# A change to a kernel

A Trainium2 kernel in Tile. Each change is traced through the code before it is run; then its result is given, and at the end why.

## The inputs

From the reference program:

~~~python
D_MODEL = 1024
BATCH = 1
SEQ = 256
DEPTH = 2
GRID_W = 64
CTX_LEN = 256
CONV_DIM = 512
CONV_WIDTH = 31
NA_HEADS = 8
NA_HEAD_DIM = 64
NA_DIM = NA_HEADS * NA_HEAD_DIM
NA_KH_MAX = 8
NA_KW = 16
C_HEADS = 16
C_KV_HEADS = 4
C_GROUP = C_HEADS // C_KV_HEADS
C_HEAD_DIM = 64
C_WINDOW = 128
C_BLOCK = 128
ROPE_BASE = 10000.0
N_GROUPS = 4
EXPERTS_PER_GROUP = 4
N_EXPERTS = N_GROUPS * EXPERTS_PER_GROUP
TOP_K = 2
D_EXPERT = 256
LN_EPS = 1e-5
NEG_INF = -1e30
kernel_name = 'hybrid_conv_natten_swa_hmoe_dit'
_drawn_inputs = setup_inputs
def setup_inputs(seed: int = 0) -> dict:
    key = jax.random.key(seed)
    ks = iter(jax.random.split(key, 32))
    f32 = jnp.float32
    n_even = (DEPTH + 1) // 2
    n_odd = DEPTH // 2
    beta = (8.0 * DEPTH) ** -0.25
    ab_cols = 2 * CONV_DIM + 3 * NA_DIM
    gqa_cols = (C_HEADS + 2 * C_KV_HEADS) * C_HEAD_DIM
    def nrm(shape, scale):
        return jax.random.normal(next(ks), shape, f32) * scale
    return {
        'x': nrm((BATCH, SEQ, D_MODEL), 1.0),
        'c': nrm((BATCH, D_MODEL), 1.0),
        'ctx': nrm((BATCH, CTX_LEN, D_MODEL), 1.0),
        'c_ctx': nrm((D_MODEL,), 1.0),
        'ada_w': nrm((DEPTH, D_MODEL, 6 * D_MODEL), 0.5 * D_MODEL ** -0.5),
        'ada_b': nrm((DEPTH, 6 * D_MODEL), 0.02),
        'ln_g': 1.0 + nrm((DEPTH, 2, D_MODEL), 0.02),
        'ln_b': nrm((DEPTH, 2, D_MODEL), 0.02),
        'ab_w_in': nrm((n_even, D_MODEL, ab_cols), D_MODEL ** -0.5),
        'ab_b_in': nrm((n_even, ab_cols), 0.02),
        'conv_w': nrm((n_even, CONV_WIDTH, CONV_DIM), CONV_WIDTH ** -0.5),
        'conv_b': nrm((n_even, CONV_DIM), 0.02),
        'conv_ln_g': 1.0 + nrm((n_even, CONV_DIM), 0.02),
        'conv_ln_b': nrm((n_even, CONV_DIM), 0.02),
        'na_rpb': nrm((n_even, NA_HEADS, 2 * NA_KH_MAX - 1, 2 * NA_KW - 1), 0.1),
        'ab_w_out': nrm((n_even, CONV_DIM + NA_DIM, D_MODEL), beta * (CONV_DIM + NA_DIM) ** -0.5),
        'ab_b_out': nrm((n_even, D_MODEL), 0.02),
        'gqa_w_in': nrm((n_odd, D_MODEL, gqa_cols), D_MODEL ** -0.5),
        'gqa_sink': nrm((n_odd, C_HEADS), 0.5),
        'gqa_w_out': nrm((n_odd, C_HEADS * C_HEAD_DIM, D_MODEL), beta * (C_HEADS * C_HEAD_DIM) ** -0.5),
        'router_group': nrm((DEPTH, D_MODEL, N_GROUPS), D_MODEL ** -0.5),
        'router_expert': nrm((DEPTH, D_MODEL, N_EXPERTS), D_MODEL ** -0.5),
        'exp_w_gate': nrm((DEPTH, N_EXPERTS, D_MODEL, D_EXPERT), D_MODEL ** -0.5),
        'exp_w_up': nrm((DEPTH, N_EXPERTS, D_MODEL, D_EXPERT), D_MODEL ** -0.5),
        'exp_w_down': nrm((DEPTH, N_EXPERTS, D_EXPERT, D_MODEL), beta * D_EXPERT ** -0.5),
    }
def setup_inputs(seed=0):
    import zlib
    import numpy as np
    out = dict(_drawn_inputs(seed))
    spreads = {}
    factors = {'ctx': 5.114,
     'ada_b': 6.403,
     'ab_b_in': 8.0,
     'conv_b': 8.0,
     'conv_ln_g': 52.905,
     'conv_ln_b': 51.701,
     'na_rpb': 64.0,
     'ab_b_out': 8.0,
     'gqa_sink': 64.0}
    for name, (base, spread) in spreads.items():
        noise = np.random.default_rng([zlib.crc32(name.encode()), seed]).standard_normal(out[name].shape)
        drawn = base * np.exp(spread * noise) if base else spread * noise
        out[name] = jnp.asarray(drawn.astype(out[name].dtype))
    for name, factor in factors.items():
        out[name] = (out[name] * factor).astype(out[name].dtype)
    return out
~~~

## The kernel

This version passes the check below. Parts that the changes do not touch are left out, as marked.

~~~python
from contextlib import ExitStack, contextmanager
from itertools import chain
import numpy as np
import concourse.bass as bass
import concourse.bacc as bacc
import concourse.tile as tile
from concourse import mybir
from concourse.bass_utils import run_bass_kernel_spmd
F32 = mybir.dt.float32
F32R = mybir.dt.float32r
BF = mybir.dt.bfloat16
I32 = mybir.dt.int32
AF = mybir.ActivationFunctionType
OP = mybir.AluOpType
# ... lines 15 to 40 left out
TAIL0 = 2
# ... lines 42 to 59 left out
    after = {}
# ... lines 61 to 102 left out
def plan1():
# ... lines 104 to 110 left out
    at = {}
    for x, c in ORDER1:
        at[x, c] = n
# ... lines 114 to 124 left out
    for u, e in enumerate(map(experts, UNITS)):
# ... lines 126 to 130 left out
        for f in range(2):
            lo = ("DVE", .6) if u == N - 1 else ("POOL", 1.25)
# ... lines 133 to 169 left out
    at = {}
    for x, c in ORDER0:
        at[x, c] = n
# ... lines 173 to 217 left out
class Kern:
    def __init__(self, ctx, tc, d, out):
        self.tc, self.nc, self.d, self.out = tc, tc.nc, d, out
        self.C = ctx.enter_context(tc.tile_pool(name="consts", bufs=1))
# ... lines 222 to 230 left out
        self.tiles = {}
        self.issued = 0
        self.after = {}
# ... lines 234 to 237 left out
        self.wq = []
        self.limit = 1 << 30
        self.W = None
# ... lines 241 to 250 left out
        self.W = old
# ... lines 252 to 292 left out
    def take(self, i=None):
        t, self.held = self.tiles.pop(min(self.tiles) if i is None else i)
        return t
    def release(self, held=None):
        held = held or self.held
        if self.lent or held[0] is self.raw:
            self.free.append(held)
        self.pump()
    def part(self, name):
        self.turn[name] ^= 1
        return self.wsp.tile([128, 2048], F32R, name=f"{name}{self.turn[name]}")
    def split(self, pool=False, n=1, bufs=None, low=False):
        w = self.take()
        h, l = bufs or (self.part("wh"), self.part("wl"))
        for i in range(n):
            s = slice(i * 2048 // n, (i + 1) * 2048 // n)
            if pool:
                self.nc.gpsimd.tensor_scalar(h[:, s], w[:, s], 1.0, 0.0, op0=OP.mult, op1=OP.add)
            else:
                self.nc.scalar.copy(h[:, s], w[:, s])
            (self.nc.gpsimd if pool or low else self.nc.vector).tensor_tensor(l[:, s], w[:, s], h[:, s].bitcast(F32), op=OP.subtract)
        self.release()
        return h, l
    def split_steps(self, n):
        w, held = self.take(), self.held
# ... lines 318 to 336 left out
    def pv(self):
        return self.ps.tile([128, 512], F32, name="pv", bufs=1)
    def aux(self):
        return self.ps.tile([128, 512], F32, name="aux", bufs=1)
# ... lines 341 to 344 left out
    def rowload(self, pool, name, src, n, bufs=1):
# ... lines 346 to 348 left out
    def load_consts(self):
# ... lines 350 to 358 left out
        self.ident = self.cb[:, C_ID:C_ID + 128]
# ... lines 360 to 366 left out
        self.rout = P.tile([128, 2, 8, 32], F32, name="rout")
# ... lines 368 to 431 left out
    def row_mod(self, p, g, j0, c, h):
        r = 32 * (j0 + h) + c
        self.nc.tensor.matmul(p, self.ident[:, r:r + 1].to_broadcast([128, 128]), self.adar[g], start=True, stop=True)
# ... lines 435 to 452 left out
    def table(self, f):
        self.nc.scalar.activation(self.C.tile([128, 1], F32, name="tab"), self.ident[:, 0:1], f)
    def transposes(self, src, k0, p=None):
        p = self.tp() if p is None else p
        for k in range(4):
            self.nc.tensor.transpose(p[:, k * 128:(k + 1) * 128], src[:, (k0 + k) * 128:(k0 + k + 1) * 128], self.ident)
        return p
    def hl_from(self, h, l, src, bias=None):
        if bias is None:
            self.nc.scalar.copy(h, src)
            self.nc.vector.tensor_tensor(l, src, h.bitcast(F32), op=OP.subtract)
        else:
            self.nc.scalar.activation(h, src, AF.Identity, bias=bias)
            self.nc.vector.scalar_tensor_tensor(l, src, bias, h.bitcast(F32), op0=OP.add, op1=OP.subtract)
    def inproj0(self, M, bo):
        nc, d, W = self.nc, self.d, self.W
# ... lines 469 to 485 left out
        w, held = self.take(), self.held
        nxt = self.part("wh"), self.part("wl")
        def cut(i):
            s = slice(i * 512, i * 512 + 512)
            nc.scalar.copy(nxt[0][:, s], w[:, s])
            nc.gpsimd.tensor_tensor(nxt[1][:, s], w[:, s], nxt[0][:, s].bitcast(F32), op=OP.subtract)
        lo = None
        for kt in range(8):
# ... lines 494 to 499 left out
            nc.scalar.copy(uh[:, kt], u)
            if lo:
                lo()
            lo = lambda kt=kt, u=u: nc.vector.tensor_tensor(ul[:, kt], u, uh[:, kt].bitcast(F32), op=OP.subtract)
        lo()
        self.release(held)
# ... lines 506 to 509 left out
        def conv(i):
# ... lines 511 to 516 left out
            for t in range(31):
                self.bgq.append(lambda t=t: tap(t))
# ... lines 519 to 533 left out
        parts = [nxt, self.split()]
        for c in range(8):
# ... lines 536 to 541 left out
            if c == 0:
# ... lines 543 to 546 left out
                nc.scalar.dma_start(self.rout, d["rout"])
# ... lines 548 to 552 left out
            parts.append(self.split())
            self.bg(TAPS_IN[c])
        pv = [self.mm() for _ in range(4)]
        for half in range(2):
            w = parts[8 + half]
            for t in range(4):
                for k in range(4):
                    kt = half * 4 + k
                    sl, ts = slice(k * 512, k * 512 + 512), slice(t * 128, t * 128 + 128)
                    self.mm3(pv[t], (uh[:, kt, ts], ul[:, kt, ts]), (w[0][:, sl], w[1][:, sl]), kt == 0, kt == 7)
            self.ada(ADA_IN[8 + half])
            self.bg(TAPS_IN[8 + half])
        for t in range(4):
            nc.scalar.copy(v[:, t, :], pv[t])
        return qT, kT, v, acc
    def attend(self, jobs, scores, vap, out, pa=None, sinks=None, hook=None):
        nc, W = self.nc, self.W
        S, P, T, R = {}, {}, {}, {}
# ... lines 571 to 573 left out
        def exps(i):
# ... lines 575 to 580 left out
            P[i] = pa[i % 4] if pa else W.tile([128, 512], F32, name="pexp", bufs=5)
# ... lines 582 to 591 left out
        def flip(i):
# ... lines 593 to 595 left out
            for k in range(nk // 128):
                nc.tensor.transpose(t[:, k * 128:(k + 1) * 128], p[:, k * 128:(k + 1) * 128], self.ident)
            T[i] = W.tile([128, 512], F32, name="pT", bufs=4)
            nc.scalar.copy(T[i][:, :nk], t[:, :nk])
        def pv(j):
            nk = jobs[j][2]
            po = self.pv()
            for k in range(nk // 128):
                for s in range(2):
                    nc.tensor.matmul(po[64 * s:64 * s + 64, :128], vap(jobs[j + s], k),
                                     T[j + s][:, k * 128:(k + 1) * 128], start=(k == 0),
                                     stop=(k == nk // 128 - 1), skip_group_check=True)
            del T[j], T[j + 1]
            return lambda: out(jobs[j], po)
        for i in range(n + 5):
# ... lines 611 to 621 left out
            if i % 2 and 0 <= i - 5 < n:
                done = pv(i - 5)
# ... lines 624 to 627 left out
    def attn0(self, M, bo, qT, kT, v, acc):
        nc, d, W = self.nc, self.d, self.W
# ... lines 630 to 634 left out
        def load_rp():
            hp = len(rp)
            rp.append(ra[:, hp % 2])
# ... lines 638 to 665 left out
        def hook(i):
            if i in WO_AT0:
                wo.append(self.split_steps(8))
# ... lines 669 to 675 left out
            if i > 32:
                banks.append(self.mm())
                nc.scalar.copy(banks[-1], bo[:, 0:512])
# ... lines 679 to 683 left out
        def cstats(t):
            p = self.tp()
            for i in range(4):
                nc.tensor.transpose(p[:, i * 128:(i + 1) * 128], acc[:, i, t // 2, t % 2 * 128:t % 2 * 128 + 128],
                                    self.ident)
# ... lines 689 to 691 left out
            nc.scalar.copy(cn[t], p)
            nc.vector.bn_stats(cst[:, t], p)
            nc.vector.bn_aggr(cmv[:, t], cst[:, t])
        def conv_ln():
# ... lines 696 to 704 left out
            for i in range(4):
                p = self.tp()
                for t in range(4):
                    nc.tensor.transpose(p[:, t * 128:(t + 1) * 128], cn[t][:, i * 128:(i + 1) * 128], self.ident)
# ... lines 709 to 712 left out
        for t in range(4):
            self.bgq.append(lambda t=t: cstats(t))
# ... lines 715 to 718 left out
    def outproj(self, l, cath, catl, tiles, order, base, hook=None, bias=None, banks=None):
        nc, T = self.nc, len(tiles)
        st, ends = {}, {}
        def bank(h):
            p = self.mm()
            if bias is not None:
                nc.scalar.copy(p, bias[:, h * 512:h * 512 + 512])
# ... lines 726 to 759 left out
        for n, g in enumerate(order[:2]):
            w = self.wq.pop(0)
# ... lines 762 to 768 left out
            if n == 0:
                self.wq.append(self.split())
                self.wq.append(self.split(bufs=[self.area(i, [2048], F32R) for i in ((0, 1) if l else (0, 2))], low=l == 0))
        name = {x: f"{x}{i}" for x, i in self.turn.items()}
        if l == 0:
            *steps, td, lg = self.tokens(tiles)
        else:
            self.lend_parts(len(self.stream), *(f"{x}{i ^ 1}" for x, i in self.turn.items()))
# ... lines 777 to 779 left out
        w = self.wq
        self.wq = []
# ... lines 782 to 814 left out
        if l:
            assert self.issued == self.at1[LENT1]
            self.free.append((self.hl, "H1", self.issued + 1))
# ... lines 818 to 823 left out
        parts = [*name.values(), *(f"{x}{i}" for x, i in self.turn.items())]
# ... lines 825 to 844 left out
    def logits(self, p, w, x):
        for kt in range(8):
            j = 32 * (kt % 4)
            self.nc.tensor.matmul(p[j:j + 32, :x(kt).shape[1]], w[:, kt], x(kt), start=(kt < 4), stop=(kt > 3),
                                  skip_group_check=True)
    def four(self, p):
        return p[:, 128:256].rearrange("p (j n) -> p n j", j=4)[:, 0:20]
    def tokens1(self):
        nc, W, P = self.nc, self.W, self.nc.gpsimd
        gb = self.affine(1)
        lg = self.C.tile([128, 2, 20], F32, name="lg")
        R = W.tile([128, 512], F32, name="pexp", bufs=5)
        R, self.lgt = R[:, :256].rearrange("p (k n) -> p k n", k=8), R[:, 256:].rearrange("p (t n) -> p t n", t=2)
        nc.vector.tensor_tensor(R, self.rout[:, 1], gb[:, 0, :, 1:2].to_broadcast([128, 8, 32]), op=OP.mult)
        td = [[], []]
        q = self.pv()
        self.logits(q, self.rout[:, 1], lambda kt: gb[:, 1, kt, 1:2])
# ... lines 862 to 868 left out
        def token(E, t, h):
            n = self.nt(2 + t)
            s = slice(h * 512, h * 512 + 512)
            x[t, h] = self.C.tile([128, 512], F32, name=("rope", "ada4")[h]) if t else W.tile([128, 512], F32, name="pexp", bufs=5)
# ... lines 873 to 879 left out
        def whole(t):
            nc.vector.tensor_scalar(lT[t], q[t][:, :128], cv, None, op0=OP.add)
            nc.tensor.transpose(q[t][:, 128:256], lT[t], self.ident)
# ... lines 883 to 885 left out
        def high(t, h):
            s = slice(h * 512, h * 512 + 512)
            nc.scalar.copy(td[0][t][:, s], x[t, h])
        def low(t, h):
            s = slice(h * 512, h * 512 + 512)
            nc.vector.tensor_tensor(td[1][t][:, s], x[t, h], td[0][t][:, s].bitcast(F32), op=OP.subtract)
        def first():
            p = turn(0)
            for h in range(2):
                nc.scalar.copy(x[0][h], p[h])
            for h in range(2):
                list(token(P, 0, h))
            q.append(self.pv())
            logits(0)
            self.m5p = [self.row_mod(self.mm(), 4, 2, 1, h) for h in range(2)]
        def second():
# ... lines 902 to 909 left out
            for h in range(2):
                nc.scalar.copy(x[1][h], p[h])
# ... lines 912 to 916 left out
            q.append(self.aux())
# ... lines 918 to 927 left out
        return first, second, td, lg
    def rows_1(self):
        nc, P = self.nc, self.nc.gpsimd
        self.gb1 = self.area(4, [2, 1024])
        for i, name in enumerate(("ln_g", "ln_b")):
# ... lines 933 to 935 left out
        for h in range(2):
            s = slice(h * 512, h * 512 + 512)
            x = self.W.tile([128, 512], F32, name="pexp", bufs=5)
# ... lines 939 to 942 left out
    def tokens(self, tiles):
        nc, C = self.nc, self.C
# ... lines 945 to 947 left out
        tT = self.part("wh").bitcast(F32).rearrange("p (a k n) -> p a k n", a=2, k=8)
        td = self.dram.tile([T * 128, 1024], F32, name="td")
        tr = self.part("wl").bitcast(F32).rearrange("p (a n) -> p a n", a=2)
# ... lines 951 to 964 left out
        def back(t):
            x = tT[:, t % 2]
            p = self.pv()
            self.logits(p, self.rout[:, l], lambda kt: x[:, kt])
            yield
            lT = self.W.tile([128, 512], F32, name="pT", bufs=4)[:, :128]
            nc.scalar.copy(lT, p[:, :128])
            q = [self.mm(), self.mm()]
            for h in range(2):
                for k in range(4):
                    nc.tensor.transpose(q[h][:, k * 128:(k + 1) * 128], x[:, 4 * h + k], self.ident)
                if h == 0:
                    nc.tensor.transpose(p[:, 128:256], lT, self.ident)
            tt = tr[:, t % 2]
            def copies():
                nc.scalar.copy(tt[:, 0:512], q[0])
                (nc.scalar.copy if t > 1 else nc.vector.tensor_copy)(tt[:, 512:1024], q[1])
# ... lines 982 to 1019 left out
    def front(self, lg, O, M, T):
        nc, V, tl = self.nc, self.nc.vector, self.small
        pr = self.pv()
        nc.tensor.matmul(pr[:, :T * 16], self.tri, M.rearrange("p t e -> p (t e)"), start=True, stop=False,
                         skip_group_check=True)
        for t in range(T - 1):
            n = T - 1 - t
            nc.tensor.matmul(pr[:, (t + 1) * 16:T * 16].rearrange("p (t e) -> p t e", e=16), self.ones,
                             M[:, t:t + 1, :].to_broadcast([128, n, 16]), start=False, stop=(t == T - 2),
                             skip_group_check=True)
        for t in range(T):
            nc.tensor.matmul(pr[:, 128:144], self.ones, M[:, t], start=(t == 0), stop=(t == T - 1),
                             skip_group_check=True)
        R = pr[:, :T * 16].rearrange("p (t e) -> p t e", e=16)
        def weights():
# ... lines 1035 to 1038 left out
            V.tensor_tensor(dg, g4, gm[:, :, None].to_broadcast([128, T, 4]), op=OP.subtract)
# ... lines 1040 to 1044 left out
            V.tensor_tensor(ew, el[:, 1], el[:, 0], op=OP.subtract)
# ... lines 1046 to 1049 left out
            wt = tl("wt", [2, T])
            V.scalar_tensor_tensor(wt[:, 0], ew, 1.0, gp, op0=OP.add, op1=OP.mult)
            V.reciprocal(wt[:, 0], wt[:, 0])
            V.tensor_tensor(wt[:, 1], wt[:, 0], ew, op=OP.mult)
            yield wt
        weights = weights()
        return R, pr[:, 128:144], lambda: next(weights)
    def rank_key(self, pcnt, R, M, T, tl, key0):
# ... lines 1058 to 1066 left out
        V.tensor_tensor(c2, by(key, 0), by(key, 1), op=OP.is_gt)
        V.reduce_sum(posn, c2, axis=AX.X)
        V.tensor_tensor(c2, by(posn, 0), by(e16, 1), op=OP.is_equal)
        V.tensor_tensor(c2, c2, by(e16, 0), op=OP.mult)
        V.reduce_sum(perm, c2, axis=AX.X)
        V.tensor_copy(pi, perm)
        def room(tab):
# ... lines 1074 to 1079 left out
            V.tensor_tensor(left, cnt, left, op=OP.subtract)
# ... lines 1081 to 1089 left out
    def route(self, lg):
        nc, W, C, V = self.nc, self.W, self.C, self.nc.vector
# ... lines 1092 to 1100 left out
        rt = dict(idx=idx, dst=dst, O=O, cs=tl("cs", [E]))
# ... lines 1102 to 1105 left out
        def make(s, mask, n):
            for k in range(2):
                nc.scalar.mul(B[:, k, 0, :, :n], mask[:, k], cb[:, C_PID:C_PID + 1])
                V.tensor_tensor(B[:, k, 1, :, :n], mask[:, k], tau[:, :, None].to_broadcast([128, T, n]), op=OP.mult)
                nc.scalar.copy(B[:, k, 3, :, :n], mask[:, k])
                if k:
                    nc.scalar.copy(B[:, k, 2, :, :n], mask[:, k])
# ... lines 1113 to 1128 left out
        def late():
# ... lines 1130 to 1157 left out
            rt["wt"] = weights()
# ... lines 1159 to 1177 left out
    def gate_up(self, p, x, w, k):
        n = len(w)
        for kt in (2 * k, 2 * k + 1):
            for j, w_j in enumerate(w):
                r = slice(128 // n * j, 128 // n * (j + 1))
                self.nc.tensor.matmul(p[r], x(kt)[:, r], w_j[:, kt % 4 * 512:kt % 4 * 512 + 512], start=(kt == 0),
                                      stop=(kt == 7), skip_group_check=True)
    def h_t(self, h, p):
        for k in range(2):
            self.nc.tensor.transpose(p[:, k * 128:(k + 1) * 128], h[:, k * 128:(k + 1) * 128], self.ident)
        yield
        hT = self.W.tile([128, 2, 128], F32, name="hT", bufs=2)
        self.nc.scalar.copy(hT, p[:, :256].rearrange("p (k s) -> p k s", k=2))
        yield hT
    def down(self, p, hT, w, f):
        n = len(w)
        for k in range(2):
            o = k * 1024 + f * 512
            for j, w_j in enumerate(w):
                s = slice(128 // n * j, 128 // n * (j + 1))
                self.nc.tensor.matmul(p[s], hT[:, k, s], w_j[:, o:o + 512], start=(k == 0), stop=(k == 1),
                                      skip_group_check=True)
    def moe(self, td, rt, m5base, m5rows, consts):
        nc, W, V = self.nc, self.W, self.nc.vector
        S, N = 512, len(UNITS0)
# ... lines 1203 to 1206 left out
        def chunks(d, u, c):
            e = UNITS0[u]
            for x in experts(e):
                if (x, c) not in d:
                    d[x, c] = self.take(self.at0[x, c]), self.held
            w = [d[x, c][0] for x in e]
            def give():
                for x in experts(e):
                    if last(x)(u):
                        self.release(d.pop((x, c))[1])
# ... lines 1217 to 1223 left out
        def tr(u, h):
# ... lines 1225 to 1228 left out
            (V.tensor_copy if h else nc.scalar.copy)(X[u][:, 4 * h:4 * h + 4], p)
            yield
        def mm(u, k):
            if k == 0:
                P[u] = self.pv() if u % 2 else self.aux()
# ... lines 1234 to 1245 left out
            for x in self.h_t(hs.pop(u), self.mm()):
                hT[u] = x
                yield
        def rows(u):
            ys[u] = m5rows(rt["cs"][:, u:u + 1], self.last[u][0] if u in self.last else None)
            yield
        def down(u, f):
            w, give = chunks(dw, u, 2)
            p = self.mm()
            self.down(p, hT[u], w, f)
            if f:
                give()
            yield
            if u == N - 1:
                end.append(p)
                if f == 0:
# ... lines 1262 to 1271 stand in the diff
                V.tensor_tensor(ys[u][:, s], p, ys[u][:, s], op=OP.mult)
            yield
        def scatter(u):
            self.scatter(yd, ys.pop(u), rt["dst"][:, u:u + 1], S, st)
            yield
        def turn(u):
            (b, held), o = self.borrow(), W.tile([128, 2, 4, 128], F32, name="rgb")
            self.last[u] = b[:, :1024], b[:, 1024:1536], held
            slot, mask = rt["last"]
            w = self.C.tile([128, 2, 4], F32, name="wlast")
            V.tensor_tensor(w, rt["wt"], mask[:, :, :, u], op=OP.mult)
            for k in range(2):
                for t in range(4):
                    i = V.tensor_scalar(o[:, k, t], self.cb[:, C_IOTA:C_IOTA + 128], slot[:, k, t:t + 1], w[:, k, t:t + 1],
# ... lines 1286 to 1291 stand in the diff
                self.limit = self.end0
                self.pump()
            yield
            p = self.mm()
            for t in range(4):
                for k in range(2):
                    nc.tensor.matmul(p[:, t * 128:t * 128 + 128], o[:, k, t], self.ident, start=(k == 0), stop=(k == 1),
                                     skip_group_check=True)
            yield
            nc.scalar.copy(self.last[u][1], p)
            yield
        def loads(t):
            self.join_load(yd, t)
            if t in (1, 3):
                self.limit = self.end0 + (2 if t > 1 else 1)
                self.pump()
# ... lines 1308 to 1330 left out
    def scatter(self, yd, y, dst, S, st=None):
        i = self.nc.gpsimd.indirect_dma_start(out=yd[:, :], out_offset=bass.IndirectOffsetOnAxis(ap=dst, axis=0),
                                              in_=y, in_offset=None, bounds_check=2 * S - 1, oob_is_err=False)
        if st is not None:
            for o in st:
                self.tc.declare_no_dep(i.ins, o.ins, reason="rows of other tokens")
            st.append(i)
    def overflow(self, T, S, td, rt, m5rows):
        nc, tc, W, V = self.nc, self.tc, self.W, self.nc.vector
        some = nc.values_load(rt["xi"][0:1, 16:17], min_val=0, max_val=16 * T)
        with tc.If(some > 0):
            for e in range(16):
                n = nc.values_load(rt["xi"][0:1, e:e + 1], min_val=0, max_val=T)
                with tc.If(n > 0):
                    ws = [r[0].tile([128, 2048], F32, name=r[1]) for r in self.free[:3]]
                    for i, w in enumerate(ws):
# ... lines 1347 to 1349 left out
                    wt = W.tile([128, 2, T], F32, name="ovw")
                    V.tensor_tensor(wt, rt["wt"], rt["O"][:, :, :, e], op=OP.mult)
                    V.tensor_tensor(wt[:, 0], wt[:, 0], wt[:, 1], op=OP.add)
                    with tc.For_i(0, n, 1):
                        V.tensor_scalar(ov, ov, -128.0, None, op0=OP.add)
                        p = self.pv()
# ... lines 1356 to 1364 left out
                        for h in range(2):
                            nc.scalar.copy(x[:, 4 * h:4 * h + 4], self.transposes(xg, 4 * h).rearrange("p (k s) -> p k s", k=4))
                        V.tensor_scalar(f[:, 0], f[:, 0], 256.0, None, op0=OP.is_ge)
                        p = self.aux()
# ... lines 1369 to 1373 left out
                        *_, hT = self.h_t(sl, self.pv())
# ... lines 1375 to 1382 left out
                        for t in range(T):
                            V.tensor_scalar(c[:, 0, t], self.cb[:, C_IOTA:C_IOTA + 128], ov[:, t:t + 1], wt[:, 0, t:t + 1],
                                            op0=OP.is_equal, op1=OP.mult)
                            nc.tensor.transpose(p[:, t * 128:t * 128 + 128], c[:, 0, t], self.ident)
                        nc.scalar.copy(c[:, 1], p.rearrange("p (t n) -> p t n", t=T))
# ... lines 1388 to 1394 left out
        W, V = self.W, self.nc.vector
# ... lines 1396 to 1403 left out
    def route1(self, lg, m5):
        nc, W, V = self.nc, self.W, self.nc.vector
# ... lines 1406 to 1410 left out
        for h in range(2):
            nc.scalar.copy(m5[:, h * 512:h * 512 + 512], self.m5p[h])
        tw = tl("tw", [T, 16, 2])
        nc.gpsimd.tensor_copy(tw[:, :, :, 0], cb[:, C_TOK:C_TOK + 2][:, :, None].to_broadcast([128, T, 16]))
        def onehot(a, b):
            G = self.C.tile([128, T, 256], F32R, name="rout")
# ... lines 1417 to 1457 left out
        V.tensor_tensor(pg, pos.rearrange("p k t -> p (k t)")[:, :, None].to_broadcast([128, 2 * T, 4]),
                        cb[:, C_G4:C_G4 + 4][:, None].to_broadcast([128, 2 * T, 4]), op=OP.subtract)
        def slots(g):
            return onehot(*([pg[:, k * T + t, g:g + 1] for t in range(T)] for k in range(2)))
        wt = weights()
        V.tensor_tensor(tmp[:, 0], is_p, wt[:, :, :, None].to_broadcast([128, 2, T, 16]), op=OP.mult)
        V.tensor_tensor(tw[:, :, :, 1], tmp[:, 0, 0], tmp[:, 0, 1], op=OP.add)
        tb = tl("tb", [len(UNITS), 2])
        rt = dict(slots=slots, O=O, tok=tb[:, :, 0], w=tb[:, :, 1], wt=wt)
        def table(G, u):
            p = self.tp()
            n, o = len(UNITS[u]), 128 * (u % 2)
            for j, e in enumerate(UNITS[u]):
                r = slice(128 // n * j, 128 // n * (j + 1))
                for t in range(T):
                    nc.tensor.matmul(p[r, 0:2], G[:, t, o + r.start:o + r.stop].bitcast(F32), tw[:, t, e], start=(t == 0),
                                     stop=(t == T - 1), skip_group_check=True)
            return p
        def copy(p, u):
            V.tensor_copy(tb[:, u], p[:, 0:2])
        def rest():
            rt["Rs"], rt["xi"] = room(cb[:, C_TAB + 16:C_TAB + 32])
        rt.update(table=table, copy=copy, rest=rest)
# ... lines 1481 to 1487 left out
    def moe1(self, td, route, m5):
        nc, W, V = self.nc, self.W, self.nc.vector
        iota = self.cb[:, C_IOTA + 1:C_IOTA + 257]
        acc = [[self.mm() for f in range(2)] for t in range(2)]
        X = [self.hl.tile([128, 8, 256], F32, name="H0")]
        N = len(UNITS)
        G = {0: next(route)}
        def rows(g, kt):
            n = min(256, 128 * (N - 2 * g))
            p = self.fetch(td, G[g], kt, n)
            if (g, kt) == (1, 0):
                X.append(self.hl.tile([128, 8, 256], F32, name="H1"))
            yield
            (nc.vector.tensor_copy if kt % 2 and g else nc.scalar.copy)(X[g % 2][:, kt, :n], p)
# ... lines 1502 to 1505 left out
        rt = next(route)
        self.table(AF.Silu)
        P, gu, hs, hT, dw, Cs, ys, gb = {}, {}, {}, {}, {}, {}, {}, []
        def mm(u, k):
            e = experts(UNITS[u])
            if k == 0:
                P[u] = self.aux()
            if k % 2 == 0:
                gu[u] = {x: (self.take(self.at1[x, k // 2]), self.held) for x in e}
            o = 128 * (u % 2)
            self.gate_up(P[u], lambda kt: X[u // 2 % 2][:, kt, o:o + 128], [gu[u][x][0] for x in UNITS[u]], k)
            if k % 2:
                for _, held in gu.pop(u).values():
                    self.release(held)
            yield
        def act(u):
            sl = W.tile([128, 256], F32, name="sl", bufs=2)
            nc.scalar.activation(sl, P[u][:, 0:256], AF.Silu)
            if u == N - 1:
                assert self.issued == len(self.stream)
                r = self.free.pop(0)
                gb.append(r[0].tile([128, 2, 1024], F32, name=r[1]))
                for i, name in enumerate(("ln_g", "ln_b")):
# ... lines 1529 to 1535 left out
        def h_t(u):
            for x in self.h_t(hs.pop(u), self.pv()):
# ... lines 1538 to 1540 left out
            Cs[u] = W.tile([128, 256], F32R, name="C", bufs=2)
            V.tensor_scalar(Cs[u], iota, rt["tok"][:, u:u + 1], None, op0=OP.is_equal)
            yield
        def down(u, f):
            if f == 0:
                dw[u] = {x: (self.take(self.at1[x, 2]), self.held) for x in experts(UNITS[u])}
            p = self.aux() if (u, f) == (N - 1, 1) else self.pv()
            self.down(p, hT[u], [dw[u][x][0] for x in UNITS[u]], f)
            if f:
                for _, held in dw.pop(u).values():
                    self.release(held)
# ... lines 1552 to 1556 left out
            hi = W.tile([128, 512], F32R, name="yh", bufs=2)
            nc.scalar.copy(hi, y)
            yield
            lo = W.tile([128, 512], F32R, name="yl", bufs=2)
            (V if u == N - 1 else nc.gpsimd).tensor_tensor(lo, y, hi.bitcast(F32), op=OP.subtract)
            ys[u, f] = hi, lo
            yield
        def comb(u, f):
            for i, y in enumerate(ys[u, f]):
                for t in range(2):
                    nc.tensor.matmul(acc[t][f], Cs[u][:, t * 128:t * 128 + 128], y, start=False,
                                     stop=(u == N - 1 and i == 1), skip_group_check=True)
            del ys[u, f]
            yield
# ... lines 1571 to 1573 left out
        def table(u):
            p = rt["table"](G[u // 2], u)
            yield
            rt["copy"](p, u)
# ... lines 1578 to 1591 left out
        kinds = dict(mm=mm, act=act, hT=h_t, C=onehot, down=down, comb=comb, slots=slots, table=table, rows=rows, rest=rest,
# ... lines 1593 to 1601 left out
    def overflow1(self, td, rt, m5, acc, end):
        nc, tc, W, V = self.nc, self.tc, self.W, self.nc.vector
        T = 2
        iota = self.cb[:, C_IOTA:C_IOTA + 256]
        some = nc.values_load(rt["xi"][0:1, 16:17], min_val=0, max_val=32)
        with tc.If(some > 0):
            for e in range(16):
                n = nc.values_load(rt["xi"][0:1, e:e + 1], min_val=0, max_val=2)
                with tc.If(n > 0):
                    ws = [r[0].tile([128, 2048], F32, name=r[1]) for r in self.free[:3]]
                    for i, w in enumerate(ws):
# ... lines 1613 to 1618 left out
                    V.tensor_tensor(we[:, :, 1], rt["O"][:, 0, :, e], rt["wt"][:, 0], op=OP.mult)
                    V.tensor_tensor(wk, rt["O"][:, 1, :, e], rt["wt"][:, 1], op=OP.mult)
                    V.tensor_tensor(we[:, :, 1], we[:, :, 1], wk, op=OP.add)
                    with tc.For_i(0, n, 1):
                        V.tensor_scalar(ov, ov, -128.0, None, op0=OP.add)
                        G = self.C.tile([128, T, 256], F32R, name="rout")
                        for t in range(T):
                            V.tensor_scalar(G[:, t, :128], iota[:, :128], ov[:, t:t + 1], None, op0=OP.is_equal)
                        X = self.hl.tile([128, 8, 256], F32, name="H0")
                        for kt in range(8):
                            (nc.scalar.copy if kt % 2 else V.tensor_copy)(X[:, kt, :128], self.fetch(td, G, kt, 128))
                        tb = self.pv()
# ... lines 1631 to 1634 left out
                        p = self.aux()
# ... lines 1636 to 1641 left out
                        *_, h = self.h_t(sl, self.pv())
                        C = W.tile([128, 256], F32R, name="C", bufs=2).bitcast(F32)
                        V.tensor_scalar(C, self.cb[:, C_IOTA + 1:C_IOTA + 257], tw[:, 0:1], None, op0=OP.is_equal)
                        for f in range(2):
# ... lines 1646 to 1651 left out
                            for t in range(T):
                                nc.tensor.matmul(acc[t][f], C[:, t * 128:t * 128 + 128], y, start=False, stop=True,
                                                 skip_group_check=True)
            end()
    def resid(self, l, tiles):
        nc = self.nc
        x = {}
        def load(h):
            x[h] = self.W.tile([128, 2, 512], F32, name="rgb")
            for i, name in enumerate(("ln_g", "ln_b")):
                a = self.d[name][l, 0, h * 512:h * 512 + 512]
                (nc.scalar if h else nc.gpsimd).dma_start(x[h][:, i], bass.AP(tensor=a.tensor, offset=a.offset, ap=[[0, 128], [1, 512]]))
        def step(h, row, first):
            if first:
# ... lines 1666 to 1670 left out
        for h in range(2):
            o += [lambda h=h, i=i, row=r: step(h, row, i == 0) for i, (_, r, _) in enumerate(tiles)]
            if h == 0:
                o.append(lambda: load(1))
        return o
    def join_load(self, yd, t):
        if t == 0:
            self.zs = {}
        self.zs[t] = z, _ = self.borrow()
        v = yd.rearrange("(k s) n -> s k n", k=2)
        for k in range(2):
            self.nc.sync.dma_start(z[:, k * 1024:(k + 1) * 1024], v[t * 128:(t + 1) * 128, k])
    def join_first(self, t, wt, pool):
        n, z, w = self.nt(t), self.zs[t][0][:, 0:1024], wt[:, 0, t:t + 1]
        if pool:
            self.nc.gpsimd.tensor_scalar(z, z, w, 0.0, op0=OP.mult, op1=OP.add)
            self.nc.gpsimd.tensor_tensor(n, n, z, op=OP.add)
        else:
            self.nc.vector.scalar_tensor_tensor(n, z, w, n, op0=OP.mult, op1=OP.add)
# ... lines 1690 to 1701 stand in the diff
        snk = self.rowload(C, "snk", self.d["sink"], 16)
        yield
        sng = C.tile([128, 16], F32, name="sng")
        nc.vector.tensor_scalar(sng, snk, -1.0, None, op0=OP.mult)
        mk = [C.tile([128, 128], BF, name=f"mk{i}") for i in range(2)]
        idb = C.tile([128, 128], BF, name="idb")
        nc.vector.tensor_copy(idb, self.ident)
        for i, o in enumerate((C_MA, C_MB)):
            nc.vector.tensor_copy(mk[i], self.cb[:, o:o + 128])
        self.sink = snk, sng, mk, idb
        yield
    def affine1(self):
        nc = self.nc
        self.gbu = gb = self.C.tile([128, 2, 8, 2], F32, name="gbt")
        for i in range(2):
            v = self.lnc[:, 0, 1, i]
            nc.vector.tensor_tensor(gb[:, i], self.mods[1][:, 1], v[:, :, None].to_broadcast([128, 8, 2]), op=OP.mult)
        nc.vector.tensor_tensor(gb[:, 1], gb[:, 1], self.mods[1][:, 0], op=OP.add)
    def u1(self, wt):
        nc, W = self.nc, self.W
# ... lines 1722 to 1737 left out
        def half(t, h):
            c, ts = t // 2, slice(t * 128, t * 128 + 128)
            p = self.transposes(self.nt(t), 4 * h)
            f = W.tile([128, 512], F32, name="pT", bufs=4).rearrange("p (k n) -> p k n", k=4)
            for k in range(4):
                kt = 4 * h + k
                q, a, b = p[:, k * 128:(k + 1) * 128], gb[:, 0, kt, c:c + 1], gb[:, 1, kt, c:c + 1]
                if t == 3 and h:
                    nc.vector.tensor_scalar(f[:, k], q, a, b, op0=OP.mult, op1=OP.add)
                else:
                    nc.scalar.activation(f[:, k], q, AF.Identity, bias=b, scale=a)
            yield
            hi = self.uh[h][:, :, ts]
            if t > 1:
                nc.gpsimd.tensor_scalar(hi, f, 1.0, 0.0, op0=OP.mult, op1=OP.add)
            else:
                nc.scalar.copy(hi, f)
            yield
            nc.vector.tensor_tensor(self.ul[h][:, :, ts], f, hi.bitcast(F32), op=OP.subtract)
# ... lines 1757 to 1774 stand in the diff
            next(a)
            if t < 3:
                rs = sums(t + 1)
            next(a)
            if t < 3:
# ... lines 1780 to 1791 stand in the diff
                next(b)
            if t:
                yield t - 1
        for *_, held in self.last.values():
            self.release(held)
        yield 3
        for held in self.held1:
            self.release(held)
    def inproj1(self, u1):
        nc, W, d = self.nc, self.W, self.d
        cos, sin = self.rope[:, 0], self.rope[:, 1]
        rpm = self.cb[:, C_RPM:C_RPM + 128]
        lat = slice(256, 512)
        v = self.area(4, [4, 256])
        def rope(dst, src, t2=None):
# ... lines 1807 to 1814 left out
        w = self.wq.pop(0)
        for t in u1:
# ... lines 1817 to 1823 left out
            nc.scalar.copy(v[:, t, :], p[:, :256])
# ... lines 1825 to 1831 left out
        def k_finish(i, s):
            r = W.tile([128, 512], F32, name="pT", bufs=4)[:, :256]
            list(rope(r, s[:, 256:512]))
            for gl in range(2):
                g = 2 * i + gl
                q, o = slice(64 * gl, 64 * gl + 64), slice(64 - 64 * gl, 128 - 64 * gl)
                for src, ks in ((s[q, 0:256], slice(0, 256)), (r[q], lat)):
                    nc.scalar.copy(kh[q, g, ks], src)
                    nc.scalar.copy(kh[o, g, ks], src)
                    for dst in (q, o):
                        nc.vector.tensor_tensor(kl[dst, g, ks], src, kh[q, g, ks].bitcast(F32), op=OP.subtract)
        def q_finish(i, s, r=None, t2=None):
            r = W.tile([128, 512], F32, name="pT", bufs=4)[:, :256] if r is None else r
            yield from rope(r, s, t2)
            for e in range(2):
                nc.scalar.copy(q2[i // 4][64 * e:64 * e + 64, i % 4, e], r[64 * e:64 * e + 64])
            yield
            for e in range(2):
                q, o = slice(64 * e, 64 * e + 64), slice(64 - 64 * e, 128 - 64 * e)
                z = q2[i // 4][:, i % 4, e]
                nc.vector.tensor_tensor(z[o], r[q], z[q].bitcast(F32), op=OP.subtract)
# ... lines 1853 to 1856 left out
        nxt = self.wq.pop(0)
        self.table(AF.Exp)
        steps = []
        for h in range(2):
            hs = slice(h * 512, h * 512 + 512)
            gb = self.nt(h).rearrange("p (i n) -> p i n", i=2)
            for i, name in enumerate(("ln_g", "ln_b")):
                a = d[name][0, 1, hs]
                nc.scalar.dma_start(gb[:, i], bass.AP(tensor=a.tensor, offset=a.offset, ap=[[0, 128], [1, 512]]))
            steps.append(lambda gb=gb: nc.gpsimd.tensor_scalar(gb, gb, ALPHA, 0.0, op0=OP.mult, op1=OP.add))
            for row in (2, 3):
                n = self.nt(row)[:, hs]
                for x, op in ((gb[:, 0], OP.mult), (gb[:, 1], OP.add)):
                    steps.append(lambda n=n, x=x, op=op: nc.gpsimd.tensor_tensor(n, n, x, op=op))
        pend, ends = None, []
        for c in range(5):
            w = nxt
            if c < 4:
                nxt = self.split(n=4)
            for e in range(2):
                i = 2 * (c - 1) + e
                p = proj(w, e * 128, slice(0, 512) if c == 0 else lat)
                if c < 4:
                    s = W.tile([128, 512], F32, name="pexp", bufs=5)
# ... lines 1881 to 1897 left out
                else:
                    ends.append(q_finish(i, s, r, t2))
        assert not steps
        return q2, kh, kl, v, chain(*ends)
    def attn1(self, q2, kh, kl, v, ends, m2):
        nc, W, d = self.nc, self.W, self.d
# ... lines 1904 to 1907 left out
        def scores(j):
# ... lines 1909 to 1912 left out
            nc.tensor.matmul(p, q, kh[:, g], start=True, stop=False, skip_group_check=True)
            nc.tensor.matmul(p, q, kl[:, g], start=False, stop=False, skip_group_check=True)
            o = 384 if qt == 0 else 256
            nc.tensor.matmul(p[:, o:o + 128], idb, mk[qt], start=False, stop=True, skip_group_check=True)
# ... lines 1917 to 1925 left out
        def hook(i):
# ... lines 1927 to 1930 left out
            if i in WO_AT:
                wo.append(self.split_steps(8))
# ... lines 1933 to 1936 left out
            if i >= 22:
                self.ada_flush()
                g, r = self.rows1
                for o, a, j, k in ((m2, 3, 0, 22), (g, 4, 0, 26), (r, 3, 2, 30)):
                    if i in (k, k + 2):
                        self.bcast_mod(o, a, j, 1, self.aux, 1.0 if o is g else None, [(i - k) // 2])
# ... lines 1943 to 1975 left out
    def mix1(self):
        nc, V = self.nc, self.nc.vector
        with self.phase("m1a"):
            a = self.inproj1(self.u1(self.rts[0]["wt"]))
# ... lines 1980 to 1991 left out
    def run(self):
# ... lines 1993 to 1996 left out
        def exp0(base):
# ... lines 1998 to 2002 left out
            for e, c in ORDER0:
                self.at0[e, c] = base + len(o)
                o.append(chunk(e, c))
            return o
        def exp1(base):
# ... lines 2008 to 2012 left out
            for e, c in ORDER1:
                self.at1[e, c] = base + len(o)
                o.append(chunk(e, c))
# ... lines 2016 to 2018 left out
        for i in range(10):
            st += ada[na:na + ADA_IN[i]]
            if i < 8:
                st.append(d["w0"][i + 2])
            na += ADA_IN[i]
        wo = [d["wo0"][i] for i in (1, 0, 2, 3)]
        for i in range(32):
            if i in WO_AT0:
                st.append(wo.pop(0))
# ... lines 2028 to 2035 left out
        for i, n in enumerate(ADA_IN1):
# ... lines 2037 to 2039 left out
        for i in range(32):
            if i in WO_AT:
                st.append(wo.pop(0))
# ... lines 2043 to 2055 left out
        with self.phase("e0") as W:
# ... lines 2057 to 2062 left out
            for h in range(2):
                a, b = (self.ident[:, r:r + 1] for r in (32 * (2 + h), 32 * (2 + h) + 1))
                nc.gpsimd.tensor_copy(one[:, h:h + 1], a)
                nc.gpsimd.tensor_tensor(one[:, 2 + h:3 + h], b, a, op=OP.subtract)
            def m5base(i):
# ... lines 2068 to 2071 left out
                nc.scalar.copy(o[:, h * 512:(h + 1) * 512], p)
# ... lines 2073 to 2079 left out
            w, held = self.take(), self.held
            b = [self.borrow(F32R, False) for _ in range(2)]
            (hi, lo), self.held1 = (t for t, _ in b), [r for _, r in b]
            nc.scalar.copy(hi, w)
            def split():
                nc.gpsimd.tensor_tensor(lo, w, hi.bitcast(F32), op=OP.subtract)
                self.release(held)
            self.wq, self.split1 = [(hi, lo)], split
            self.recall()
        with self.mixer():
            td, lg = self.mix1()
            with self.phase("e1") as W:
# ... lines 2092 to 2105 left out
                def centre(t, f):
                    s = slice(f * 512, f * 512 + 512)
                    V.scalar_tensor_tensor(self.nt(2 + t)[:, s], acc[t][f], mv[:, t, 0:1], gb[:, 0, s], op0=OP.subtract, op1=OP.mult)
# ... lines 2109 to 2131 left out
def _const_blob():
# ... lines 2133 to 2136 left out
    part = (i // 32) * 32 + (i % 32 + 16) % 32
    c[part, C_RPM + i] = 1.0
# ... lines 2139 to 2152 left out
    for l, o in enumerate((C_KEY, C_KEY1)):
# ... lines 2154 to 2157 left out
    for u, e in enumerate(UNITS):
# ... lines 2159 to 2162 left out
    for u, e in reversed(list(enumerate(UNITS0))):
        for j, x in reversed(list(enumerate(e))):
# ... lines 2165 to 2188 left out
def kernel(**inputs):
    a = {k: np.asarray(v) for k, v in inputs.items()}
# ... lines 2191 to 2200 left out
    rout = np.concatenate([a["router_group"], a["router_expert"], np.zeros((2, 1024, 12), f)], 2)
    gu = np.concatenate([a["exp_w_gate"], a["exp_w_up"]], 3).reshape(2, 16, 8, 128, 512).transpose(0, 1, 3, 2, 4)
    dn = a["exp_w_down"].reshape(2, 16, 2, 128, 1024).transpose(0, 1, 3, 2, 4)
    ins = dict(
# ... lines 2205 to 2207 left out
        rpb=_rpb_tiles(a["na_rpb"][0]), rout=rout.reshape(2, 8, 128, 32).transpose(2, 0, 1, 3),
# ... lines 2209 to 2213 left out
    ins = {k: np.ascontiguousarray(v, dtype=f) for k, v in ins.items()}
    nc = bacc.Bacc("TRN2", target_bir_lowering=False, num_devices=1)
    d = {k: nc.dram_tensor(k, v.shape, F32, kind="ExternalInput").ap() for k, v in ins.items()}
# ... lines 2217 to 2220 left out
~~~

## The check

Each version is built for the chip and then run in the instruction-level simulator with its race detector on. The run must end, and the outputs must be finite and agree with the reference within bounds. A version can fail by a data race, a semaphore race, a deadlock, NaN or inf, wrong values, a read of memory that it has not written, or a refusal by the build. The simulator fills memory that was never written with NaN and refuses most reads of bytes that still belong to an earlier tile. Tile gives a tile its slot at its first write; tiles of one tag take their slots in the order in which the code first writes them, while other ready work may be reordered; a deadlock over slots is found when the kernel is built. The race detector takes semaphore waits and drains, with what follows from them, as order. Queue order serves between TensorE's matmuls and transposes, except in the row-tile case below; on another engine it does not order a compute instruction's write after an earlier compute instruction's read, whatever the distance. It also counts as data races, when nothing orders them, two engines on one PSUM bank and 32-partition quadrant, reads included; two matmuls from different row tiles of one tiling mode into one bank and quadrant; and two Pool instructions in which different Q7 cores both read or both write the same 16 partitions, the cores being counted from each operand's start partition. A wait on an engine's compute instruction covers its earlier compute instructions. Most reads of SBUF or PSUM bytes last written under another tensor's name are refused, padding included.

## Change 1, to the kernel above

~~~diff
--- before.py
+++ after.py
@@ -1262,10 +1262,10 @@
                     yield
                     return
                 self.first = [self.mm() for h in range(2)]
+                self.join(0, self.first)
                 for i in range(TAIL0 - 1):
                     self.comb(0, i, self.first)
                 self.overflow(4, S, td, rt, m5rows)
-                self.join_first(0, rt["wt"], False)
                 self.join_first(1, rt["wt"], True)
             for f, p in enumerate(end) if u == N - 1 else ((f, p),):
                 s = slice(f * 512, f * 512 + 512)
@@ -1286,6 +1286,8 @@
                                         op0=OP.is_equal, op1=OP.mult)
             if u == N - 2:
                 self.affine1()
+                self.joins = {}
+                self.join_weights(W.tile([128, 2, 128], F32, name="diag"), ((0, 0), (0, 1)), rt["wt"])
             if u == N - 1:
                 for k in range(1, 3):
                     self.after[self.end0 - k] = i.ins.name
@@ -1690,12 +1692,22 @@
     def comb(self, t, i, p):
         y, c, _ = list(self.last.values())[i]
         for h in range(2):
-            self.nc.tensor.matmul(p[h], c[:, t * 128:t * 128 + 128], y[:, h * 512:h * 512 + 512], start=(i == 0),
-                                  stop=(i == TAIL0 - 1), skip_group_check=True)
+            self.nc.tensor.matmul(p[h], c[:, t * 128:t * 128 + 128], y[:, h * 512:h * 512 + 512],
+                                  start=(i == 0 and t not in self.joins), stop=(i == TAIL0 - 1), skip_group_check=True)
         return p
+    def join_weights(self, d, which, wt):
+        for i, (t, k) in enumerate(which):
+            self.nc.vector.tensor_scalar(d[:, i], self.ident, wt[:, k, t:t + 1], None, op0=OP.mult)
+            self.joins.setdefault(t, []).append((k, d[:, i]))
+    def join(self, t, p):
+        for i, (k, x) in enumerate(self.joins[t]):
+            for h in range(2):
+                o = k * 1024 + h * 512
+                self.nc.tensor.matmul(p[h], x, self.zs[t][0][:, o:o + 512], start=(i == 0), stop=False, skip_group_check=True)
     def join_second(self, t, wt):
         n, (z, held) = self.nt(t), self.zs.pop(t)
-        self.nc.vector.scalar_tensor_tensor(n, z[:, 1024:2048], wt[:, 1, t:t + 1], n, op0=OP.mult, op1=OP.add)
+        if t not in self.joins:
+            self.nc.vector.scalar_tensor_tensor(n, z[:, 1024:2048], wt[:, 1, t:t + 1], n, op0=OP.mult, op1=OP.add)
         self.release(held)
     def attn1_consts(self):
         nc, C = self.nc, self.C
@@ -1757,18 +1769,24 @@
             yield
         def comb(t, p):
             ps[t] = p
+            if t in self.joins:
+                self.join(t, p)
             for i in range(TAIL0):
                 self.comb(t, i, p)
         ps = {0: self.comb(0, TAIL0 - 1, self.first)}
+        self.join_weights(W.tile([128, 4, 128], F32, name="pexp", bufs=5), ((1, 1), (2, 1)), wt)
         comb(1, [self.mm(), self.mm()])
-        comb(2, [self.pv(), self.aux()])
         self.join_second(0, wt)
+        w, held = self.take(), self.held
+        lo, hi = self.part("wh"), self.part("wl")
+        nc.scalar.copy(hi, w)
         norm(0, sums(0))
-        self.join_second(1, wt)
         self.split1()
         for t in range(2, 4):
             self.join_first(t, wt, True)
-        self.wq.append(self.split(pool=True))
+        nc.gpsimd.tensor_tensor(lo, w, hi.bitcast(F32), op=OP.subtract)
+        self.release(held)
+        self.wq.append((hi, lo))
         lo = []
         for t in range(4):
             a, b = half(t, 0), half(t, 1)
@@ -1780,12 +1798,15 @@
                 norm(t + 1, rs)
             if t:
                 next(lo.pop())
-            if t < 2:
-                self.join_second(t + 2, wt)
             next(b)
             next(b)
             if t == 0:
+                comb(2, [self.pv(), self.aux()])
+                self.join_second(1, wt)
+            if t == 1:
                 comb(3, [self.mm(), self.mm()])
+                self.join_second(2, wt)
+                self.join_second(3, wt)
             next(a)
             lo.append(b)
             if t == 3:
~~~

### Trace

1. The diff, hunk by hunk.
 - `down`, unit N-1, f=1: `self.join(0, self.first)` now precedes `comb(0, 0)` and the overflow block; `join_first(0, …, False)` is removed. Touches two `mm` banks, `zs[0]` and row tile 0.
 - `turn(N-2)`: `self.joins = {}` and a `diag` tile [128,2,128] F32 in pool `W` of phase e0, filled for (0,0) and (0,1).
 - `comb`: start is now `i == 0 and t not in self.joins`. New `join_weights` and `join`; `join_second` skips its Vector add when t is in `joins`, but still pops and releases.
 - `u1`: a `pexp` tile [128,4,128] for (1,1) and (2,1); `split(pool=True)` becomes `take`, two `part` tiles, a ScalarE copy and a Pool subtract; `comb(2)`, `comb(3)` and the `join_second` calls move.

2. Which terms reach each token tile? The join owes w0·z0 + w1·z1.
 - t=0: `join_first(0)` is gone and `join_second(0)` adds nothing. `joins[0]` holds k=0 and k=1, so `join` covers columns o=0, 512 and o=1024, 1536. Both terms once.
 - t=1: `join_first(1, …, True)` remains, and (1,1) gives k=1 by matmul.
 - t=2: `join_first(2)` in the Pool loop, then (2,1).
 - t=3: `join_first(3)`, and `join_second(3)` still adds on VectorE because 3 is not in `joins`.
 Each term occurs once. The Pool version of `join_first` scales `z[:, 0:1024]` in place, but `join` for t=1 and t=2 reads only 1024:2048. Tile 0 is read unscaled in both halves, and nothing scales it any more.

3. Diagonal algebra. `d[:, i]` is ident times a [P,1] scalar, so row r carries w[r] at column r; `matmul(p[h], x, z)` computes x.T @ z, and a diagonal is its own transpose. Can 0·NaN spread from an unwritten `yd` row? The replaced code did z·w+n on every row and both halves of the same tile, so a NaN there would already have entered n. Finite rows give finite products, so mixing rows with zero weights adds zero.

4. Accumulation flags. For t=0 the sequence per bank h is join i=0 `start=True`, join i=1 `start=False`, comb i=0 with `start=False` because 0 is in `joins`, then comb i=1 with stop. For t=1 and t=2 there is one join entry with start, then two combs. For t=3, comb i=0 starts the group. Each p[h] is a separate 512-column fp32 tile, a full 2 KiB bank, so no start clears the written-bits of a neighbour. The Trainium skill's PSUM page says that a matmul with the first flag clears the whole bank on its quadrants; with one group per bank that is harmless. All are K=M=128, so no row tiles mix.

5. Is `self.joins` defined before any `comb`? `turn(N-2)` creates it. The `comb(0, 0, …)` in `down` indexes `self.last.values()[0]`, which `turn` stores; so a `turn` came first, and unit N-2 is the first of the two tail units. `rt["wt"]` is already read earlier in the same `turn`. The variable `i` used by `self.after[...] = i.ins.name` belongs to `turn` and is not rebound by the call. Closed.

6. Is `zs[0]` loaded by the time of `join(0)`? The removed `join_first(0)` read `self.zs[0]` just after the overflow, and the printed overflow code calls no `join_load`, so the load was traced before. Moving the read up by three calls stays after it. TensorE now waits for that DMA, which waits for scatters of earlier units; none of those needs a later matmul. Do `first` (two banks) and `end` (two banks) fit? They were all held at this place before, when `comb(0,0)` ran.

7. Does the overflow change anything that the early join misses? Its printed lines scale one-hot rows by `wt`, using `pv` and `aux`; its final write is left out. `zs[0]` had been loaded before it in the old version too, so a change to `yd` would not have been seen in either. An addition to n commutes with the PSUM sum.

8. `diag` space: 2·128·4 = 1,024 bytes per partition and buffer, in W of e0. The pool's default bufs and the e0 total are left out; the growth is small and no sum can be formed. Its readers, `join(0)`, stand inside `moe` of e0, so it does not outlive the pool by the printed code.

9. The `pexp` tile in m1a: 4·128·4 = 2,048 bytes, the size of the tag in `inproj1` with `bufs=5`. Only slices 0 and 1 are written and only they are read. It is held until `comb(2)` at the end of t=0, before the first `yield`, so the `s` tiles of `inproj1` come after its last reader. Hidden lines of `u1` could use the tag, but five simultaneous holders would be needed; none is printed.

10. Does `take()` find a tile? Earlier it followed two releases and `split1`; now only `join_second(0)` precedes it. `loads(3)` raised the limit to `end0 + 2`, enough for chunks end0 and end0+1; the first was taken in e0. `join_second(0)` calls `release` and so pumps immediately before `take`, so the second chunk likely has a slot by then. `take` sets `self.held`, kept locally as `held`; `split1` uses its own closure's `held`, so no release is crossed.

11. Slots of `part("wh")` and `part("wl")`: could one still belong to a borrowed tile read later, giving a cycle? Reads of `zs[2]`, `zs[3]` and the `last` tiles followed the split in the old order as well (`comb(3)`, `join_second(2)`, `join_second(3)`), and that version passed. `zs[1]` is the only one whose last read used to come just before the split; its new last read is `join(1)` in `comb(1, …)`, also before the copy. `join_second(1)` afterwards touches no bytes. Likely no cycle. The roles are swapped (lo in `wh`, hi in `wl`), but the tuple appended is `(hi, lo)`, and both tiles are F32R [128,2048].

12. The name `lo`: bound to a tile, used in the subtract and in `wq.append`, then rebound to `[]`. The printed `half` uses `self.ul` and its own `hi`. The Pool subtract reads two SBUF tensors and writes SBUF, which is legal; the ScalarE copy precedes it and the read of `hi` is a tracked dependence.

13. Loop by hand.
 - Before: comb(1) on two `mm`, join(1) reads `zs[1]`; sums(0), norm(0).
 - t=0: sums(1), norm(1); then comb(2) on `pv`/`aux`, with join(2) reading `zs[2]`, still in the dict; pop 1.
 - t=1: sums(2) finds `ps[2]`; then comb(3) on `mm`; pop 2, pop 3 with the add to n(3); yield 0.
 - t=2: sums(3) finds `ps[3]` and n(3) complete.
 - t=3: no sums.
 At the first yield the open banks are those of comb(3), as before; comb(2) has been consumed at t=1. Each pop follows the last `join` or read of that tile.

14. Release order now puts zs[0], the `split1` holder and w ahead of zs[1]. Even if the slots are dealt out in another order, every slot's old accesses precede its release, so a later chunk load waits only backwards. The stream order, and thus what `take` returns, is unchanged.

15. Weighing: no printed line gives a wrong term, open group or early read. The riskiest new access is TensorE's read of `zs[0]` in `join(0)`, closed by the removed `join_first(0)` having needed the same load at the same place; next is the earlier write of the `part` tiles, closed by `join(1)` preceding them. What remains is 1 KiB of unseen space in e0 and hidden users of `pexp`. The forecast is that the check passes.

Verdict before the run: it passes the check (chance of passing: 80 in 100).

### Result

The version passed the check. It also gave the right result on a Trainium2 chip.

## Why change 1 passed

A near version deadlocked:

~~~text
DeadlockException: Deadlock detected!
Tile rout_3386 (needed by I-3387, InstTensorScalarPtr from kernel.py::1702) is waiting for a slot of tag 'rout' (without tag= or offset=, a tile's tag is its name) of pool 'consts' (bufs=1); all of that tag's slots are held by rout_96.
If the tiles on a line above must be live at the same time, raise bufs= for their tag or give some of them another tag.
  line 2239, in kernel: with tile.TileContext(nc) as tc, ExitStack() as ctx:
~~~

From that version to this one:

~~~diff
--- before.py
+++ after.py
@@ -1287,5 +1287,6 @@
             if u == N - 2:
                 self.affine1()
-                self.join_weights(rt["wt"])
+                self.joins = {}
+                self.join_weights(W.tile([128, 2, 128], F32, name="diag"), ((0, 0), (0, 1)), rt["wt"])
             if u == N - 1:
                 for k in range(1, 3):
@@ -1695,10 +1696,8 @@
                                   start=(i == 0 and t not in self.joins), stop=(i == TAIL0 - 1), skip_group_check=True)
         return p
-    def join_weights(self, wt):
-        d = self.C.tile([128, 4, 128], F32, name="rout")
-        self.joins = {0: ((0, d[:, 0]),(1, d[:, 1]),)}
-        for t, js in self.joins.items():
-            for k, x in js:
-                self.nc.vector.tensor_scalar(x, self.ident, wt[:, k, t:t + 1], None, op0=OP.mult)
+    def join_weights(self, d, which, wt):
+        for i, (t, k) in enumerate(which):
+            self.nc.vector.tensor_scalar(d[:, i], self.ident, wt[:, k, t:t + 1], None, op0=OP.mult)
+            self.joins.setdefault(t, []).append((k, d[:, i]))
     def join(self, t, p):
         for i, (k, x) in enumerate(self.joins[t]):
@@ -1776,4 +1775,5 @@
                 self.comb(t, i, p)
         ps = {0: self.comb(0, TAIL0 - 1, self.first)}
+        self.join_weights(W.tile([128, 4, 128], F32, name="pexp", bufs=5), ((1, 1), (2, 1)), wt)
         comb(1, [self.mm(), self.mm()])
         self.join_second(0, wt)
~~~

`turn(N-2)` needs diagonal weights while phase e0 still runs, and the memory for them could most easily have broken the change. This version writes them to `W.tile([128, 2, 128], F32, name="diag")`, a tag of its own whose slot no other tile holds.

The near version took `self.C.tile([128, 4, 128], F32, name="rout")`. The message names an InstTensorScalarPtr that needs `rout_3386`, with the single slot (bufs=1) of tag `rout` in `consts` held by `rout_96`. The printed code makes `rout_96` very likely `self.rout`, the router table from `load_consts`. `tokens1` still reads `self.rout[:, 1]`, in a VectorE multiply and in `logits`, after u1. The old tile could not be released before those reads. They come after the blocked multiply in the code, and `logits` there writes a `pv` bank, whose slot is dealt in code order behind layer-1 tiles that depend on the diagonals through `join`.

The rule comes from the message and the check: with one slot in a tag, the next tile's first write waits for its old tile's last use, and the build deadlocks if that use in turn waits for that write. The first later `rout` tile in `route1` is safe because it comes after the `tokens1` reads.

The arithmetic holds too. Each z term enters once, by matmul or by `join_first`/`join_second`, and only a first `join` or a first `comb` without `joins` starts a bank.

The trace in hindsight. The forecast was right. Steps 2, 4 and 13 decide it, closing the terms, the start flags and the bank order. The place where the near version broke gets only step 8, which notes that `diag` is read inside e0 but never weighs a shared tag such as `rout`.

Step 6 is false in "Moving the read up by three calls": `join(0)` passes two, one `comb` (TAIL0 - 1 = 1) and `overflow`.

Step 11 is false in "`zs[1]` is the only one": in the old order `join_second(0)` also read `zs[0]` before the split. Its new last read is `join(0)`, earlier still, so the conclusion stands.

Steps 6, 7, 10 and 13 rest partly on left-out lines (`loads` order, overflow's end, `pump`, `sums`). The result settles the doubts over e0 space and hidden `pexp` users.

To carry over. When a change puts a new tile in a single-slot tag, find the last read of the tile now holding it. If that read comes later in the code than the new tile's first write and depends on it, directly or through slots, as with `self.rout[:, 1]` in `tokens1`, the build deadlocks.
